# A change to a kernel

A Trainium2 kernel in raw Bass. Each change is traced through the code before it is run; then its result is given, and at the end why.

## The inputs

From the reference program:

~~~python
D_MODEL = 1024
BATCH = 1
SEQ = 2048
DEPTH = 1
DEC_BATCH = 8
DEC_SEQ = 8
PAST_LEN = 16384
PAGE_SIZE = 128
N_MIXERS = 2
SSM_WIDTH = D_MODEL // 2
SSM_GROUP = 16
SSM_GROUPS = SSM_WIDTH // SSM_GROUP
SSM_STATE = 64
SGU_WIDTH = D_MODEL
SGU_HEADS = 8
SGU_HEAD_DIM = SGU_WIDTH // SGU_HEADS
CHUNK = 128
N_EXPERT_GROUPS = 4
EXPERTS_PER_GROUP = 4
N_EXPERTS = N_EXPERT_GROUPS * EXPERTS_PER_GROUP
TOP_K = 2
D_EXPERT = D_MODEL // 4
EPS = 1e-6
kernel_name = "hybrid_s5_sgu_hmoe_step"
_drawn_inputs = setup_inputs
def setup_inputs(seed: int = 0) -> dict:
    key = jax.random.key(seed)
    ks = jax.random.split(key, 32)
    f32 = jnp.float32
    n = jnp.arange(SSM_STATE, dtype=f32)
    return {
        "x_prompt": _normal(ks[0], (BATCH, SEQ, D_MODEL), 1.0),
        "x_sample": _normal(ks[1], (DEC_BATCH, DEC_SEQ, D_MODEL), 1.0),
        "state_ssm_re": _normal(ks[2], (DEC_BATCH, SSM_GROUPS, SSM_STATE), 0.1),
        "state_ssm_im": _normal(ks[3], (DEC_BATCH, SSM_GROUPS, SSM_STATE), 0.1),
        "norm_mix": 1.0 + _normal(ks[4], (DEPTH, D_MODEL), 0.05),
        "norm_ffn": 1.0 + _normal(ks[5], (DEPTH, D_MODEL), 0.05),
        "norm_final": 1.0 + _normal(ks[6], (D_MODEL,), 0.05),
        "ssm_w_in": _normal(ks[7], (D_MODEL, SSM_WIDTH), D_MODEL ** -0.5),
        "ssm_lambda_re": -0.5 + _normal(ks[8], (SSM_GROUPS, SSM_STATE), 0.01),
        "ssm_lambda_im": math.pi * n[None, :] + _normal(ks[9], (SSM_GROUPS, SSM_STATE), 0.01),
        "ssm_log_step": jax.random.uniform(ks[10], (SSM_GROUPS,), f32, math.log(1e-3), math.log(1e-1)),
        "ssm_b_re": _normal(ks[11], (SSM_GROUPS, SSM_STATE, SSM_GROUP), (2 * SSM_GROUP) ** -0.5),
        "ssm_b_im": _normal(ks[12], (SSM_GROUPS, SSM_STATE, SSM_GROUP), (2 * SSM_GROUP) ** -0.5),
        "ssm_c_re": _normal(ks[13], (SSM_GROUPS, SSM_GROUP, SSM_STATE), (2 * SSM_STATE) ** -0.5),
        "ssm_c_im": _normal(ks[14], (SSM_GROUPS, SSM_GROUP, SSM_STATE), (2 * SSM_STATE) ** -0.5),
        "ssm_d": 1.0 + _normal(ks[15], (SSM_GROUPS, SSM_GROUP), 0.1),
        "ssm_w_out": _normal(ks[16], (SSM_WIDTH, 2 * D_MODEL), SSM_WIDTH ** -0.5),
        "sgu_w_in": _normal(ks[17], (D_MODEL, 2 * SGU_WIDTH), D_MODEL ** -0.5),
        "sgu_norm_g": 1.0 + _normal(ks[18], (SGU_WIDTH,), 0.05),
        "sgu_norm_b": _normal(ks[19], (SGU_WIDTH,), 0.02),
        "sgu_w_s": _normal(ks[20], (SGU_HEADS, CHUNK, CHUNK), CHUNK ** -0.5),
        "sgu_b_s": 1.0 + _normal(ks[21], (SGU_HEADS, CHUNK), 0.1),
        "sgu_w_out": _normal(ks[22], (SGU_WIDTH, D_MODEL), SGU_WIDTH ** -0.5),
        "moe_router_group": _normal(ks[23], (DEPTH, D_MODEL, N_EXPERT_GROUPS), D_MODEL ** -0.5),
        "moe_router_expert": _normal(ks[24], (DEPTH, D_MODEL, N_EXPERTS), D_MODEL ** -0.5),
        "moe_w_gate": _normal(ks[25], (DEPTH, N_EXPERTS, D_MODEL, D_EXPERT), D_MODEL ** -0.5),
        "moe_w_up": _normal(ks[26], (DEPTH, N_EXPERTS, D_MODEL, D_EXPERT), D_MODEL ** -0.5),
        "moe_w_down": _normal(ks[27], (DEPTH, N_EXPERTS, D_EXPERT, D_MODEL), D_EXPERT ** -0.5),
    }
def setup_inputs(seed=0):
    import zlib
    import numpy as np
    out = dict(_drawn_inputs(seed))
    spreads = {}
    factors = {}
    for name, (base, spread) in spreads.items():
        noise = np.random.default_rng([zlib.crc32(name.encode()), seed]).standard_normal(out[name].shape)
        drawn = base * np.exp(spread * noise) if base else spread * noise
        out[name] = jnp.asarray(drawn.astype(out[name].dtype))
    for name, factor in factors.items():
        out[name] = (out[name] * factor).astype(out[name].dtype)
    return out
~~~

## The kernel

This version passes the check below. Parts that the changes do not touch are left out, as marked.

~~~python
from contextlib import ExitStack
import concourse.bass as bass
from concourse import mybir
F32 = mybir.dt.float32
I32 = mybir.dt.int32
U32 = mybir.dt.uint32
F32R = mybir.dt.float32r
ALU = mybir.AluOpType
ACT = mybir.ActivationFunctionType
AX = mybir.AxisListType.X
ds = bass.ds
P = 128
D = 1024
SEQ, DECB, DECS = 2048, 8, 8
L = 8
NCH = DECB + SEQ // L
NP_CH = SEQ // L
NT = NCH * L
KD = D // P
W = 512
G, GC, ST = 32, 16, 64
PR = G // 2
CB = W // P
TT = -(-NT // P)
TF = NT // P
LAST = NT - TF * P
NG, NEG, NE = 4, 4, 16
DE = 256
SLOTS = (2 * NT + NE * (P - 1)) // P
EPS = 1e-6
INV_2PI = 0.15915494309189535
ROUND = 12582912.0
PI_HI, PI_MID, PI_LO = 6.28125, 0.0019350051879882812, 3.0199159819e-07
PI_IN = 3.1415925
RSQRT_SEED = 1597463007.0
EW = KD * 2 * DE + (DE // P) * D
CUTS, UP_CUTS = 3, 2
CW = EW // CUTS
FULL = 2 * NT // P
C_EXP, C_AT, C_NEXT, C_USED = (i * SLOTS for i in range(4))
SKIP = 1
NF = 4
def hybrid_kernel(nc, x_rows, x_cols, s0, par, b_in, c_in, d_in, gmix, gffn, gfin, w_in, w_out, w_route,
                  w_gu, w_dn, y_out, st_out):
    uD = nc.dram_tensor("u_by_step", (L, P, CB, NCH), F32, kind="Internal").ap()
    yD = nc.dram_tensor("y_by_block", (CB, P, 8, NCH), F32, kind="Internal").ap()
    x2D = nc.dram_tensor("x_sums", (NT + P, D), F32, kind="Internal").ap()
    xnD = nc.dram_tensor("x_normed", (NT, D), F32, kind="Internal").ap()
    outer = ExitStack()
    with outer:
        scope = [outer]
        def sb(name, shape, dt=F32):
            return scope[0].enter_context(nc.sbuf_tensor(name, shape, dt))
        def sem(name):
            return outer.enter_context(nc.semaphore(name))
        def cut(ap, n):
            return ap[0:n]
        pbig = outer.enter_context(nc.psum_tensor("pbig", [P, 8, 512], F32))
# ... lines 59 to 71 left out
        scope[0] = umix
        U = sb("U", [P, G, NCH])
        FO = sb("FO", [P, 2, PR, DECB + 1])
        mix = ExitStack()
        scope[0] = mix
        PAR = sb("PAR", [P, 3, PR])
        s0_sb = sb("s0_sb", [P, 2, PR, DECB])
        BC = sb("BC", [P, 4, PR, GC])
# ... lines 80 to 82 left out
        PW = sb("PW", [P, 3, L + 1, PR])
        PH = sb("PH", [P, 2, 8, PR])
        tq = sb("tq", [P, 2, PR * 4])
        BB = sb("BB", [P, 2, PR, GC])
        WT = sb("WT", [P, 2, PR, NP_CH])
        E = sb("E", [P, 2, PR, L * GC])
        CL = sb("CL", [P, 2, PR, (L + 1) * GC])
        T = sb("T", [P, G, L * GC])
        F0 = sb("F0", [P, 2, PR, DECB])
        aonly = ExitStack()
        scope[0] = aonly
# ... lines 94 to 96 left out
        AN = uT[1][:, :, :].rearrange("p b k -> p (b k)")[:, 0:5 * 9 * PR].rearrange("p (f l r) -> p f l r", f=5, l=9)
# ... lines 98 to 105 left out
        scope[0] = bonly
# ... lines 107 to 109 left out
        ES = [sb(f"ES{b}", [P, 2, P]) for b in range(2)]
        NS = [sb(f"NS{b}", [P, 2, P]) for b in range(2)]
        TS = [sb(f"TS{b}", [P, 2, P]) for b in range(2)]
        MZ = [sb(f"MZ{b}", [P, 2, 2, P]) for b in range(2)]
# ... lines 114 to 118 left out
        scope[0] = cst
# ... lines 120 to 129 left out
        xnT = sb("xnT", [P, KD, P])
        ssq = sb("ssq", [P, TT])
        nv = sb("nv", [P, 8])
        nvi = sb("nvi", [P, 2], I32)
        cst.close()
        umix.close()
        dst = ExitStack()
        scope[0] = dst
        R3 = [sb(f"R3{i}", [P, TT, 4]) for i in range(10)]
        R1 = [sb(f"R1{i}", [P, TT]) for i in range(12)]
        L4 = sb("L4", [P, TT, NG, NEG])
        E1 = sb("E1", [P, TT, NG, NEG])
        E2 = sb("E2", [P, TT, NG, NEG])
        EE = sb("EE", [P, TT, NG, NEG])
# ... lines 144 to 149 left out
        tei = sb("tei", [P, 2, NE], I32)
        desc = sb("desc", [P, 4])
        iot = sb("iot", [P, P])
        tokid = sb("tokid", [P, TT])
        si = sb("si", [P, 2, 2, TT], I32)
        sf = sb("sf", [P, 2, 2, TT])
        oh_lo = [sb(f"oh_lo{b}", [P, P]) for b in range(4)]
        oh_hi = [sb(f"oh_hi{b}", [P, 2, SLOTS]) for b in range(4)]
        cw = sb("cw", [P, 2, TT])
        slot_i = sb("slot_i", [P, 2, TT], I32)
        vals = sb("vals", [P, 2, TT, 2])
        spare = sb("spare", [P, 1])
        rowf = sb("rowf", [P, 2, SLOTS])
        cmpe = sb("cmpe", [1, SLOTS, NE])
        eof = sb("eof", [1, 6, SLOTS])
        dst.close()
        est = ExitStack()
        scope[0] = est
        xg = [sb(f"xg{b}", [P, D]) for b in range(2)]
        xgH = [sb(f"xgH{b}", [P, KD, P], F32R) for b in range(2)]
        xgL = [sb(f"xgL{b}", [P, KD, P], F32R) for b in range(2)]
        sl = sb("sl", [P, DE])
        hh = [sb(f"hh{b}", [P, DE]) for b in range(2)]
        hTH = [sb(f"hTH{b}", [P, 2, P], F32R) for b in range(2)]
        hTL = [sb(f"hTL{b}", [P, 2, P], F32R) for b in range(2)]
        yo = [sb(f"yo{b}", [P, D]) for b in range(2)]
        wst = ExitStack()
        scope[0] = wst
        WR = sb("WR", [P, 2 * EW])
        WH = sb("WH", [P, 2 * EW], F32R)
        WL = sb("WL", [P, 2 * EW], F32R)
        wst.close()
        scope[0] = est
        fx = [sb(f"fx{b}", [P, D]) for b in range(NF)]
        fo = [sb(f"fo{b}", [P, D]) for b in range(NF)]
        fss = sb("fss", [P, NF])
        fnv = sb("fnv", [P, 2, NF])
        fj = sb("fj", [P, D])
        est.close()
# ... lines 189 to 195 left out
acc_done spare_set f_in0 f_in1 f_in2 f_in3 f_sq f_out f_st0 f_st1 f_st2 f_st3 dchf f_std""".split()
        S = {n: sem(n) for n in names}
        block = outer.enter_context(nc.Block())
        def steps(eng, n, step):
            step(0, 0)
            step(1, 1)
            with eng.Fori(1, n // 2) as i:
                step(2 * i, 0)
                step(2 * i + 1, 1)
        def early(t, n=2):
            return isinstance(t, int) and t < n
        def used(eng, t):
            return eng.value_load(ctrl[0:1, ds(C_AT + t, 1)], min_val=0, max_val=EW) != SKIP
        class Chain:
            def __init__(self, eng, s):
                self.eng, self.s, self.n = eng, s, 0
            def __call__(self, ins):
                self.n += 1
                ins.then_inc(self.s, 1)
                self.eng.wait_ge(self.s, self.n)
        @block.sync
        def _(sp):
# ... lines 218 to 226 left out
            for j in range(L):
                sp.wait_ge(S["u_evac"], CB * (j + 1))
                if j + 2 < L:
                    sp.wait_ge(S["sq_done"], j + 1)
# ... lines 231 to 236 left out
                if j >= L - 4:
# ... lines 238 to 240 left out
                    for i in range(L):
                        sp.dma_start(T[i * GC:(i + 1) * GC, n * 8:(n + 1) * 8, i * GC:L * GC],
                                     Kp[n % 2][:, :, 0:(L - i) * GC]).then_inc(S["t_in"], 16)
            sp.wait_ge(S["um_done"], CB * L)
            sp.wait_ge(S["tabs_ready"], 1)
            sp.wait_ge(S["t_in"], 16 * L * 4)
            sp.dma_start(w2[:, :, :], w_out).then_inc(S["wout_in"], 16)
            for cb in range(CB):
                sp.wait_ge(S["gelu_done"], 8 * (cb + 1))
                sp.dma_start(yD[cb], U[:, cb * 8:(cb + 1) * 8, :]).then_inc(S["y_stored"], 16)
                if cb == CB - 1:
                    sp.wait_ge(S["fo_done"], 2 * PR)
                    sp.wait_ge(S["y_done"], G)
                sp.wait_ge(S["y_stored"], 16 * (cb + 1))
                for g in range(8):
                    sp.dma_start(U[g * GC:(g + 1) * GC, cb * 8:(cb + 1) * 8, :],
                                 yD[cb].rearrange("(i c) g k -> g c i k", c=GC)[g]).then_inc(S["y_in"], 16)
            sp.dma_start(st_out, FO[:, :, :, :]).then_inc(S["st_stored"], 16)
            def c_load(t, b, rows=P):
                if not early(t):
                    sp.wait_ge(S["x2_done"], t - 1)
                sp.dma_start(cut(xr[b], rows)[:, :], x_rows[ds(t * P, rows), :]).then_inc(S[f"xr_in{b}"], 16)
            def c_store(t, b, rows=P):
                sp.wait_ge(S["x2_done"], t + 1)
                sp.dma_start(x2D[ds(t * P, rows), :], cut(x2[b], rows)[:, :]).then_inc(S[f"x2_st{b}"], 16)
                sp.wait_ge(S["xn_done"], t + 1)
                sp.dma_start(xnD[ds(t * P, rows), :], cut(xn[b], rows)[:, :]).then_inc(S[f"xn_st{b}"], 16)
# ... lines 268 to 277 left out
                c_store(2 * i + 1, 1)
                c_load(2 * i + 3, 1)
            c_store(TF - 2, 0)
            c_load(TF, 0, LAST)
            c_store(TF - 1, 1)
            c_store(TF, 0, LAST)
            sp.wait_ge(S["ctl_done"], 1)
            for e in range(NE):
                if e >= 1:
                    sp.wait_ge(S["wts"], 32 * e)
                if e >= 2:
                    sp.wait_ge(S["lo_split"], CUTS * (e - 1))
                at = e % 2 * EW
                sp.dma_start(WR[:, at:at + KD * 2 * DE], w_gu[e]).then_inc(S["wts"], 16)
                sp.dma_start(WR[:, at + KD * 2 * DE:at + EW], w_dn[e]).then_inc(S["wts"], 16)
            def f_load(t, b, rows=P):
                sp.dma_start(cut(fx[b], rows)[:, :], x2D[ds(t * P, rows), :]).then_inc(S[f"f_in{b}"], 16)
            def f_store(t, b, rows=P):
                sp.wait_ge(S["f_out"], t + 1)
                sp.dma_start(y_out[ds(t * P, rows), :], cut(fo[b], rows)[:, :]).then_inc(S[f"f_st{b}"], 16)
# ... lines 298 to 313 left out
        def _(pool):
# ... lines 315 to 325 left out
            def cmul(ore, oim, are, aim, bre, bim, ta, tb):
                ch(pool.tensor_tensor(ta, are, bre, ALU.mult))
                ch(pool.tensor_tensor(ore, aim, bim, ALU.mult))
                ch(pool.tensor_tensor(ore, ta, ore, ALU.subtract))
                ch(pool.tensor_tensor(ta, are, bim, ALU.mult))
                ch(pool.tensor_tensor(oim, aim, bre, ALU.mult))
                ch(pool.tensor_tensor(oim, ta, oim, ALU.add))
            m, hp = L + 1, PR // 2
            def v4(ap):
                return ap.rearrange("p r (d c) -> p r d c", c=GC)
            def over_c(ap, h):
                return ap[:, :, h].rearrange("p d r -> p r d").unsqueeze(3).to_broadcast([P, hp, m, GC])
            def over_d(ap, h):
                return ap[:, h, :].unsqueeze(2).to_broadcast([P, hp, m, GC])
            for h in (slice(0, hp), slice(hp, PR)):
# ... lines 341 to 372 left out
            pool.memset(p1[:, 0:1], 0.0).then_inc(S["tabs_ready"], 1)
            pool.wait_ge(S["um_done"], CB * L)
            pool.wait_ge(S["u_evac"], CB * L)
            pool.wait_ge(S["u_stored"], 16 * L)
            pool.wait_ge(S["t_in"], 16 * L * 4)
# ... lines 378 to 380 left out
            def b_copy_e(r, b):
                if not early(r):
                    pool.wait_ge(S["tr_done"], r - 1)
                pool.tensor_copy(ES[b][:, :, :], E[:, :, ds(r, 1), :].rearrange("p a o k -> p a (o k)")).then_inc(S["es_done"], 1)
            def b_copy(r, b):
                if not early(r):
                    pool.wait_ge(S["y_done"], 2 * r - 2)
                pool.tensor_copy(NS[b][:, :, :], CL[:, :, ds(r, 1), GC:(L + 1) * GC].rearrange("p a o k -> p a (o k)")).then_inc(S["cp_done"], 1)
                pool.tensor_copy(TS[b][:, :, :], T[:, ds(2 * r, 2), :]).then_inc(S["cp_done"], 1)
                pool.tensor_copy(Sp[b][:, :, 0:DECB], s0_sb[:, :, ds(r, 1), :].rearrange("p a o k -> p a (o k)")).then_inc(S["cp_done"], 1)
# ... lines 391 to 399 left out
            for b in range(2):
                b_copy(PR - 2 + b, b)
            pool.wait_ge(S["y_in"], 16 * CB * 8)
            yflat = U[:, :, :].rearrange("p (b i) k -> p b (i k)", b=CB)
            def c_copy(t, b, rows=P):
                if not early(t):
                    pool.wait_ge(S["ys_lo"], t - 1)
                pool.tensor_copy(ys[b][:, :, 0:rows], yflat[:, :, ds(t * P, rows)]).then_inc(S["ys_done"], 1)
# ... lines 408 to 412 left out
            for b in range(2):
                pool.wait_ge(S[f"xn_st{b}"], 16 * (TF // 2 + 1 - b))
                pool.wait_ge(S[f"x2_st{b}"], 16 * (TF // 2 + 1 - b))
            pool.iota(iot[:, :], [[1, P]], base=0, channel_multiplier=0, allow_small_or_imprecise_dtypes=True).then_inc(S["d_iota"], 1)
            pool.iota(tokid[:, :], [[P, TT]], base=1, channel_multiplier=1, allow_small_or_imprecise_dtypes=True).then_inc(S["d_iota"], 1)
            pool.iota(spare[:, :], [[0, 1]], base=NT + 1, channel_multiplier=1, allow_small_or_imprecise_dtypes=True).then_inc(S["d_iota"], 1)
            pool.iota(desc[:, :], [[-1, 4]], base=4, channel_multiplier=0, allow_small_or_imprecise_dtypes=True).then_inc(S["d_iota"], 1)
            pool.wait_ge(S["ctl_done"], 1)
            def gather(t):
                if t >= 2:
                    pool.wait_ge(S["xgt_done"], 2 * t - 2)
                pool.indirect_dma_start(xg[t % 2][:, :], None, xnD,
                                        bass.IndirectOffsetOnAxis(ap=token_of[:, t:t + 1], axis=0)).then_inc(S[f"gat{t % 2}"], 16)
            def scatter(t):
                pool.wait_ge(S["dn_evac"], t + 1)
                if t >= 1:
                    pool.wait_ge(S["acc_done"], 16 * t)
                pool.indirect_dma_start(x2D, bass.IndirectOffsetOnAxis(ap=sum_of[:, t:t + 1], axis=0), yo[t % 2][:, :], None,
                                        compute_op=ALU.add).then_inc(S["acc_done"], 16)
            def if_used(transfer, t):
                if t < FULL:
                    transfer(t)
                else:
                    with pool.If(used(pool, t)):
                        transfer(t)
# ... lines 438 to 444 left out
        def _(act):
# ... lines 446 to 453 left out
            def a_step(j, b):
                i = j // 2 if isinstance(j, int) else None
                act.wait_ge(S[f"x_in{b}"], 8 * (j - b) + 16)
                if not (isinstance(j, int) and j == 0):
                    act.wait_ge(S["red_done"], j)
                act.activation(sq[:, :, :], xT[b][:, :, :], ACT.Square).then_inc(S["sq_done"], 1)
                act.wait_ge(S["var_done"], j + 1)
                act.activation(rst[b][:, :], rst[b][:, :], ACT.Sqrt).then_inc(S["std_done"], 1)
            def k_out(n):
                act.wait_ge(S["k_done"], n + 1)
                if n >= 2:
                    act.wait_ge(S["t_in"], 16 * L * (n - 1))
                for h in range(2):
                    act.activation(Kp[n % 2][:, :, :].rearrange("c (r h) k -> c r h k", h=2)[:, :, h, :],
                                   pbig[0:GC, 6 + h, :].rearrange("p (g k) -> p g k", g=4), ACT.Copy).then_inc(S["k_evac"], 1)
            for j in range(L):
                a_step(j, j % 2)
# ... lines 471 to 473 left out
            def b_mz(r, b):
                act.wait_ge(S["tr_done"], r + 1)
                if not early(r):
                    act.wait_ge(S["v_done"], r - 1)
                tr = pbig[:, 4, 0:2 * P].rearrange("p (a m) -> p a m", a=2)
                act.activation(MZ[b][:, 0, :, 0:ST], tr[:, :, 0:ST], ACT.Copy).then_inc(S["mz_done"], 1)
                act.activation(MZ[b][:, 1, :, ST:P], tr[:, :, ST:P], ACT.Copy).then_inc(S["mz_done"], 1)
            def b_gelu(r):
                for g in range(2):
                    act.wait_ge(S["y_done"], 2 * r + g + 1)
                    act.activation(U[:, ds(2 * r + g, 1), :].rearrange("p o k -> p (o k)"), pbig[:, 5 + g, 0:NCH],
                                   ACT.Gelu_apprx_tanh).then_inc(S["gelu_done"], 1)
# ... lines 486 to 494 left out
                for b in range(2):
                    b_gelu(2 * i + b)
            b_gelu(PR - 2)
            b_gelu(PR - 1)
            act.wait_ge(S["wout_in"], 16)
            act.wait_ge(S["gelu_done"], G)
            act.wait_ge(S["y_stored"], 16 * CB)
            for n in (2, 3, 0, 1):
                c = slice(n * 512, (n + 1) * 512)
                act.activation(w2H[:, :, c], w2[:, :, c], ACT.Copy).then_inc(S["w2_hi"], 1)
            def c_y_hi(t, b, rows=P):
                act.wait_ge(S["ys_done"], t + 1)
                if not early(t):
                    act.wait_ge(S["a_done"], 4 * t - 4)
                act.activation(ysH[b][:, :, 0:rows], ys[b][:, :, 0:rows], ACT.Copy).then_inc(S["ys_hi"], 1)
            def c_gate(t, b, rows=P):
                if not early(t, 1):
                    act.wait_ge(S["x2_done"], t)
                for n in range(2):
                    act.wait_ge(S["a_done"], 4 * t + 3 + n)
                    act.activation(sg[0:rows, n * 512:(n + 1) * 512], pbig[0:rows, 2 + n, :], ACT.Sigmoid).then_inc(S["sig_done"], 1)
                act.wait_ge(S["x2_done"], t + 1)
                act.activation(junk[0:rows, :], x2[b][0:rows, :], ACT.Square, accum_out=ssq[0:rows, ds(t, 1)]).then_inc(S["ssq_done"], 1)
            def c_turned(t, rows=P):
                for n in range(2):
                    act.wait_ge(S["xt_done"], 2 * t + n + 1)
                    if n == 0 and not early(t, 1):
                        act.wait_ge(S["rl_done"], t)
                    act.activation(xnT[:, 4 * n:4 * n + 4, 0:rows],
                                   pbig[:, 4 + n, :].rearrange("p (a m) -> p a m", a=4)[:, :, 0:rows], ACT.Copy).then_inc(S["xt_evac"], 1)
            def c_routed(t, rows=P):
                act.wait_ge(S["rl_done"], t + 1)
                act.activation(logit[0:rows, ds(t, 1), :].rearrange("p o k -> p (o k)"), pbig[0:rows, 6, 0:20], ACT.Copy).then_inc(S["rl_evac"], 1)
            c_y_hi(0, 0)
            c_y_hi(1, 1)
# ... lines 530 to 554 left out
            c_turned(TF, LAST)
            c_routed(TF, LAST)
            act.wait_ge(S["exp_in"], 1)
            act.activation(R3[1][:, :, :], R3[0][:, :, :], ACT.Exp).then_inc(S["exp_d"], 1)
            act.wait_ge(S["exp_in"], 2)
            act.activation(R1[5][:, :], R1[4][:, :], ACT.Exp).then_inc(S["exp_d"], 1)
            act.wait_ge(S["ctl_done"], 1)
            def e_x(s, b):
                if not early(s):
                    act.wait_ge(S["gu_done"], s - 1)
                for n in range(2):
                    act.wait_ge(S["xgt_done"], 2 * s + n + 1)
                    act.activation(xgH[b][:, 4 * n:4 * n + 4, :], pbig[:, 4 + n, :].rearrange("p (a m) -> p a m", a=4), ACT.Copy).then_inc(S["xgt_evac"], 1)
            def e_silu(s, b):
                act.wait_ge(S["gu_done"], s + 1)
                if not early(s, 1):
                    act.wait_ge(S["h_done"], s)
                act.activation(sl[:, :], pbig[:, 6, 0:DE], ACT.Silu).then_inc(S["sl_done"], 1)
            def e_y(s, b, maybe=False):
                if maybe:
                    with act.If(used(act, s)):
                        e_y_out(s, b)
                    with act.Else():
                        act.wait_ge(S["dn_done"], s + 2)
                        act.wait_ge(S["dn_evac"], s)
                        act.nop().then_inc(S["dn_evac"], 1)
                else:
                    e_y_out(s, b)
            def e_y_out(s, b):
                act.wait_ge(S["dn_done"], s + 2)
                if not early(s):
                    act.wait_ge(S["acc_done"], 16 * s - 16)
                act.wait_ge(S["ctl_done"], 1)
                act.activation(yo[b][:, :].rearrange("p (a m) -> p a m", a=2), pbig[:, 0:2, :], ACT.Copy,
                               scale=cw_of[:, ds(s, 1)]).then_inc(S["dn_evac"], 1)
            def e_word(s):
                return act.value_load(ctrl[0:1, ds(C_NEXT + s, 1)], min_val=0, max_val=EW)
            def e_split(s, to, part):
                with act.If(to != SKIP):
                    if part == 0:
                        e = act.value_load(ctrl[0:1, ds(C_EXP + s, 1)], min_val=0, max_val=NE - 1)
                        act.wait_ge(S["wts"], e * 32 + 64)
                    if not early(s, 1):
                        act.wait_ge(S["dn_done"] if part else S["gu_done"], s + part)
                    act.wait_ge(S["ctl_done"], 1)
                    for c in (range(UP_CUTS), range(UP_CUTS, CUTS))[part]:
                        act.activation(WH[:, ds(to + c * CW, CW)], WR[:, ds(to + c * CW, CW)], ACT.Copy).then_inc(S["hi_split"], 1)
            act.wait_ge(S["wts"], 32)
            for c in range(CUTS):
                act.activation(WH[:, c * CW:(c + 1) * CW], WR[:, c * CW:(c + 1) * CW], ACT.Copy).then_inc(S["hi_split"], 1)
            def e_act(s, b, to, ahead=True, last=False, maybe=False):
                then = None
                if not last:
                    e_split(s, to, 0)
                e_silu(s, b)
                if not last:
                    e_x(s + 1, 1 - b)
                    if ahead:
                        then = e_word(s + 1)
                if not early(s, 1):
                    e_y(s - 1, 1 - b, maybe)
                if not last:
                    e_split(s, to, 1)
                return then
# ... lines 619 to 621 left out
            def four(i, maybe):
                to = e_word(4 * i + 2)
                for n in range(2, 6):
                    to = e_act(4 * i + n, n % 2, to, ahead=n < 5, maybe=maybe)
# ... lines 626 to 634 left out
            def f_norm(t, b, rows=P):
                act.wait_ge(S[f"f_in{b}"], 16 * (t // NF) + 16 if isinstance(t, int) else 4 * (t - b) + 16)
                act.activation(fj[0:rows, :], fx[b][0:rows, :], ACT.Square, accum_out=fss[0:rows, b:b + 1]).then_inc(S["f_sq"], 1)
                act.wait_ge(S["f_sq"], t + 1)
                if not early(t, NF):
                    act.wait_ge(S["f_out"], t - NF + 1)
                act.activation(fnv[0:rows, 0, b:b + 1], fss[0:rows, b:b + 1], ACT.Sqrt, scale=1.0 / D,
                               bias=epsc[0:rows, 0:1]).then_inc(S["f_std"], 1)
# ... lines 643 to 649 left out
        def _(pe):
            def k_groups(n):
                pe.wait_ge(S["cl_ready"], 1)
                if n >= 1:
                    pe.wait_ge(S["k_evac"], 2 * n)
                for h in range(2):
                    for q in range(4):
                        r = 4 * n + q
                        for a in range(2):
                            mm = pe.matmul(pbig[0:GC, 6 + h, q * P:(q + 1) * P], BB[h * ST:(h + 1) * ST, a, r, :],
                                           CL[h * ST:(h + 1) * ST, a, r, 0:L * GC], start=(a == 0), stop=(a == 1))
                mm.then_inc(S["k_done"], 1)
            pe.wait_ge(S["w_scaled"], KD)
            pe.wait_ge(S["c_pool"], 1)
# ... lines 664 to 696 left out
            def b_out(r, b):
                pe.wait_ge(S["cp_done"], 3 * r + 3)
                pe.wait_ge(S["sp_done"], 2 * r + 2)
                for g in range(2):
                    if not early(r, 1):
                        pe.wait_ge(S["gelu_done"], 2 * r - 1 + g)
                    h = g * ST
                    out = pbig[:, 5 + g, 0:NCH]
                    pe.matmul(out, TS[b][:, g, :], U[:, ds(2 * r + g, 1), :].rearrange("p o k -> p (o k)"), start=True, stop=False)
                    pe.matmul(out, NS[b][h:h + ST, 0, :], Sp[b][h:h + ST, 0, 0:NCH], start=False, stop=False)
                    pe.matmul(out, NS[b][h:h + ST, 1, :], Sp[b][h:h + ST, 1, 0:NCH], start=False, stop=True).then_inc(S["y_done"], 1)
# ... lines 708 to 720 left out
            def c_proj(t, b, ns, rows=P):
                if 2 in ns:
                    pe.wait_ge(S["ys_lo"], t + 1)
                for n in ns:
# ... lines 725 to 728 left out
                    for k in range(CB):
# ... lines 730 to 732 left out
                        mm = pe.matmul(pbig[0:rows, n, :], ysL[b][:, k, 0:rows], w2H[:, k, c], start=False, stop=(k == CB - 1))
                    mm.then_inc(S["a_done"], 1)
            def c_turn(t, b, rows=P):
                pe.wait_ge(S["xn_done"], t + 1)
                for n in range(2):
                    if not early(t, 1):
                        pe.wait_ge(S["xt_evac"], 2 * t - 1 + n)
                    for k in range(4):
                        mm = pe.transpose(pbig[:, 4 + n, k * P:k * P + rows], xn[b][0:rows, (4 * n + k) * P:(4 * n + k + 1) * P],
                                          ident[0:rows, 0:rows])
                    mm.then_inc(S["xt_done"], 1)
            def c_logit(t, rows=P):
                pe.wait_ge(S["xt_evac"], 2 * t + 2)
                if not early(t, 1):
                    pe.wait_ge(S["rl_evac"], t)
                for k in range(KD):
                    mm = pe.matmul(pbig[0:rows, 6, 0:20], xnT[:, k, 0:rows], wr_sb[:, k, :], start=(k == 0), stop=(k == KD - 1))
                mm.then_inc(S["rl_done"], 1)
            def c_step(t, b, rows=P, prev=2):
                c_proj(t, b, (2, 3), rows)
                if prev > 1:
                    c_logit(t - 2)
                c_proj(t, b, (0, 1), rows)
                if prev > 0:
                    c_turn(t - 1, 1 - b)
# ... lines 758 to 763 left out
            c_logit(TF - 1)
            c_turn(TF, 0, LAST)
            c_logit(TF, LAST)
            pe.wait_ge(S["d_ready"], 1)
            pe.matmul(pbig[:, 0, 0:TT * NE], upper[:, :], EE[:, :, :, :].rearrange("p t g e -> p (t g e)"), start=True, stop=True)
            pe.matmul(pbig[:, 1, 0:TT * NE], ones[:, :], EE[:, :, :, :].rearrange("p t g e -> p (t g e)"), start=True, stop=True).then_inc(S["cnt_done"], 1)
            for n in range(2 * TT):
                pe.wait_ge(S["one_hot_done"], n + 1)
                mm = pe.matmul(pbig[:, 2, 0:2 * SLOTS], oh_lo[n % 4][:, :], oh_hi[n % 4][:, :, :].rearrange("p a s -> p (a s)"), start=(n == 0), stop=(n == 2 * TT - 1))
                mm.then_inc(S["tbl_done"], 1)
            pe.wait_ge(S["ctl_done"], 1)
            pe.nop().then_inc(S["dn_done"], 1)
            def e_turn(s, b, at=None):
                if at is None:
                    e_turn_rows(s, b)
                else:
                    with pe.If(at != SKIP):
                        e_turn_rows(s, b)
                    with pe.Else():
                        pe.wait_ge(S["xgt_lo"], 2 * s)
                        pe.nop().then_inc(S["xgt_done"], 2)
            def e_turn_rows(s, b):
                pe.wait_ge(S[f"gat{b}"], 8 * (s - b) + 16)
                for n in range(2):
                    if not early(s, 1):
                        pe.wait_ge(S["xgt_evac"], 2 * s - 1 + n)
                        pe.wait_ge(S["xgt_lo"], 2 * s - 1 + n)
                    for k in range(4):
                        mm = pe.transpose(pbig[:, 4 + n, k * P:(k + 1) * P], xg[b][:, (4 * n + k) * P:(4 * n + k + 1) * P], ident[:, :])
                    mm.then_inc(S["xgt_done"], 1)
            def e_up(s, b, off, e, maybe):
                pe.wait_ge(S["xgt_evac"], 2 * s + 2)
                if not early(s, 1):
                    pe.wait_ge(S["h_done"], s)
                pe.wait_ge(S["lo_split"], e * CUTS + UP_CUTS)
                pe.wait_ge(S["ctl_done"], 1)
                if maybe:
                    with pe.If(off != SKIP):
# ... lines 802 to 806 left out
            def e_up_products(s, b, off):
                for k in range(KD):
                    w = ds(off + k * 2 * DE, 2 * DE)
                    pe.matmul(pbig[:, 6, :], xgH[b][:, k, :], WH[:, w], start=(k == 0), stop=False)
                    pe.matmul(pbig[:, 6, :], xgH[b][:, k, :], WL[:, w], start=False, stop=False)
                pe.wait_ge(S["xgt_lo"], 2 * s + 2)
                for k in range(KD):
                    mm = pe.matmul(pbig[:, 6, :], xgL[b][:, k, :], WH[:, ds(off + k * 2 * DE, 2 * DE)], start=False, stop=(k == KD - 1))
                mm.then_inc(S["gu_done"], 1)
            def e_hturn(s, b):
                pe.wait_ge(S["h_done"], s + 1)
                if not early(s, 1):
                    pe.wait_ge(S["ht_evac"], s)
                for k in range(2):
                    mm = pe.transpose(pbig[:, 7, k * P:(k + 1) * P], hh[b][:, k * P:(k + 1) * P], ident[:, :])
                mm.then_inc(S["ht_done"], 1)
            def e_down(s, b, off, e, maybe):
                pe.wait_ge(S["ht_evac"], s + 1)
                if not early(s, 1):
                    pe.wait_ge(S["dn_evac"], s)
                pe.wait_ge(S["lo_split"], e * CUTS + CUTS)
                pe.wait_ge(S["ctl_done"], 1)
                if maybe:
                    with pe.If(off != SKIP):
# ... lines 831 to 835 left out
            def e_down_products(s, b, off):
                for n in range(2):
                    for k in range(2):
                        w = ds(off + (KD * 2 * DE + k * D + n * 512), 512)
                        pe.matmul(pbig[:, n, :], hTH[b][:, k, :], WH[:, w], start=(k == 0), stop=False)
                        pe.matmul(pbig[:, n, :], hTH[b][:, k, :], WL[:, w], start=False, stop=False)
                        mm = pe.matmul(pbig[:, n, :], hTL[b][:, k, :], WH[:, w], start=False, stop=(k == 1))
                mm.then_inc(S["dn_done"], 1)
            def words(s):
                return (pe.value_load(ctrl[0:1, ds(C_AT + s, 1)], min_val=0, max_val=EW),
                        pe.value_load(ctrl[0:1, ds(C_EXP + s, 1)], min_val=0, max_val=NE - 1))
            def e_step(s, b, before, last=False, maybe=False, turned=False):
                now = words(s)
                if before and not turned:
                    e_hturn(s - 1, 1 - b)
                e_up(s, b, *now, maybe)
                if not last:
                    e_turn(s + 1, 1 - b, words(s + 1)[0] if maybe else None)
                if before:
                    e_down(s - 1, 1 - b, *before, maybe)
                return now
# ... lines 857 to 859 left out
            def four(i, maybe):
                now = words(4 * i + 1)
                for n in range(2, 6):
                    now = e_step(4 * i + n, n % 2, now, maybe=maybe, turned=maybe and n == 2)
# ... lines 864 to 876 left out
        def _(dve):
# ... lines 878 to 906 left out
            def cmul(ore, oim, are, aim, bre, bim, ta, tb):
                ch(tt(ta, are, bre, ALU.mult))
                ch(tt(tb, aim, bim, ALU.mult))
                ch(tt(ore, ta, tb, ALU.subtract))
                ch(tt(ta, are, bim, ALU.mult))
                ch(tt(tb, aim, bre, ALU.mult))
                ch(tt(oim, ta, tb, ALU.add))
# ... lines 914 to 919 left out
                def bc(a):
                    return PW[:, a, lo:lo + 1, :].to_broadcast([P, lo, PR])
# ... lines 922 to 1000 left out
                    dve.tensor_copy(FO[:, :, ds(r, 1), DECB:DECB + 1].rearrange("p a o k -> p a (o k)"), Sp[b][:, :, NCH:NCH + 1]).then_inc(S["fo_done"], 2)
# ... lines 1002 to 1010 left out
            def c_y_lo(t, b, rows=P):
                dve.wait_ge(S["ys_hi"], t + 1)
                tt(ysL[b][:, :, 0:rows], ys[b][:, :, 0:rows], ysH[b][:, :, 0:rows].bitcast(F32), ALU.subtract).then_inc(S["ys_lo"], 1)
            NC = 12
            def c_mix(t, b, rows=P):
                at = [0]
                def lk(ins):
                    at[0] += 1
                    ins.then_inc(S["dchc"], 1)
                    dve.wait_ge(S["dchc"], NC * t + at[0])
# ... lines 1021 to 1056 left out
            def b4(ap):
                return ap.unsqueeze(2).to_broadcast(n3)
            def first_max(oh, src, mx, ta):
                dch(dve.tensor_reduce(mx, src, AX, ALU.max))
                dch(tt(ta, src, b4(mx), ALU.is_equal))
                dch(tt(ta, ta, desc[:, :].unsqueeze(1).to_broadcast(n3), ALU.mult))
                dch(dve.tensor_reduce(R1[11][:, :], ta, AX, ALU.max))
                dch(tt(oh, ta, b4(R1[11][:, :]), ALU.is_equal))
# ... lines 1065 to 1112 left out
            for c, EX in enumerate((E1, E2)):
                ef = EX[:, :, :, :].rearrange("p t g e -> p t (g e)")
                dch(tt(ef, ef, spos[:, :, :], ALU.mult))
                dch(dve.tensor_reduce(R1[8 + c][:, :], ef, AX, ALU.add))
                dch(ts(slot_i[:, c, :], R1[8 + c][:, :], -1.0, None, ALU.add))
                dch(ts(si[:, c, 0, :], slot_i[:, c, :], 7, None, ALU.arith_shift_right))
                dch(ts(si[:, c, 1, :], slot_i[:, c, :], P - 1, None, ALU.bitwise_and))
                dch(dve.tensor_copy(vals[:, c, :, 0], tokid[:, :]))
                dch(dve.tensor_copy(vals[:, c, :, 1], cw[:, c, :]))
            dch(dve.tensor_copy(sf[:, :, :, :], si[:, :, :, :]))
            for n in range(2 * TT):
                c, t = n % 2, n // 2
                if n >= 4:
                    dve.wait_ge(S["tbl_done"], n - 3)
                dch(ts(oh_lo[n % 4][:, :], iot[:, :], sf[:, c, 1, t:t + 1], None, ALU.is_equal))
                stt(oh_hi[n % 4][:, :, :], iot[:, 0:SLOTS].unsqueeze(1).to_broadcast([P, 2, SLOTS]), sf[:, c, 0, t:t + 1],
                    vals[:, c, t, :].unsqueeze(2).to_broadcast([P, 2, SLOTS]), ALU.is_equal, ALU.mult).then_inc(S["one_hot_done"], 1)
            dch(tt(cmpe[:, :, :], cum[0:1, :].unsqueeze(1).to_broadcast([1, SLOTS, NE]), iot[0:1, 0:SLOTS].unsqueeze(2).to_broadcast([1, SLOTS, NE]), ALU.is_le))
            e_ = eof[:, 0, :]
            dch(dve.tensor_reduce(e_, cmpe[:, :, :], AX, ALU.add))
            dch(ts(e_, e_, float(NE - 1), None, ALU.min))
            def word(c):
                return ctrl[:, c:c + SLOTS]
# ... lines 1136 to 1140 left out
            dch(ts(n_, word(C_AT), -float(EW), float(EW - SKIP), ALU.mult, ALU.add))
            dch(tt(n_, n_, f_, ALU.mult))
            dch(ts(word(C_NEXT), n_, float(SKIP), None, ALU.add))
            dch(ts(n_, iot[0:1, 0:SLOTS], cum[0:1, NE - 1:NE], float(SKIP - EW), ALU.is_ge, ALU.mult))
            dch(stt(word(C_AT), word(C_AT), float(EW), n_, ALU.mult, ALU.add))
            dch(dve.tensor_copy(ctrl[:, C_USED:C_USED + 1], cum[0:1, NE - 1:NE]))
            dve.wait_ge(S["tbl_done"], 2 * TT)
            held = pbig[:, 2, 0:SLOTS]
            dch(ts(token_of[:, :], held, 1.0, -1.0, ALU.max, ALU.add))
            dch(ts(rowf[:, 0, :], held, 0.0, spare[:, 0:1], ALU.is_equal, ALU.mult))
            dch(stt(rowf[:, 1, :], held, -1.0, rowf[:, 0, :], ALU.add, ALU.add))
            dch(dve.tensor_copy(sum_of[:, :], rowf[:, 1, :]))
            dch(dve.tensor_copy(cw_of[:, :], pbig[:, 2, SLOTS:2 * SLOTS]))
            dve.nop().then_inc(S["ctl_done"], 1)
            def e_x_lo(s, b):
                for n in range(2):
                    dve.wait_ge(S["xgt_evac"], 2 * s + n + 1)
                    if n == 0 and not early(s):
                        dve.wait_ge(S["gu_done"], s - 1)
                    tt(xgL[b][:, 4 * n:4 * n + 4, :], pbig[:, 4 + n, :].rearrange("p (a m) -> p a m", a=4),
                       xgH[b][:, 4 * n:4 * n + 4, :].bitcast(F32), ALU.subtract).then_inc(S["xgt_lo"], 1)
            def e_h(s, b):
                dve.wait_ge(S["sl_done"], s + 1)
                if not early(s):
                    dve.wait_ge(S["ht_done"], s - 1)
                tt(hh[b][:, :], sl[:, :], pbig[:, 6, DE:2 * DE], ALU.mult).then_inc(S["h_done"], 1)
            def e_ht(s, b):
                dve.wait_ge(S["ht_done"], s + 1)
                if not early(s):
                    dve.wait_ge(S["dn_done"], s)
                ht = pbig[:, 7, 0:2 * P].rearrange("p (a m) -> p a m", a=2)
                dve.tensor_copy(hTH[b][:, :, :], ht).then_inc(S["dche"], 1)
                dve.wait_ge(S["dche"], s + 1)
                tt(hTL[b][:, :, :], ht, hTH[b][:, :, :].bitcast(F32), ALU.subtract).then_inc(S["ht_evac"], 1)
            def e_word(s):
                return dve.value_load(ctrl[0:1, ds(C_NEXT + s, 1)], min_val=0, max_val=EW)
            def e_split(s, to, part):
                with dve.If(to != SKIP):
                    e = dve.value_load(ctrl[0:1, ds(C_EXP + s, 1)], min_val=0, max_val=NE - 1)
                    for c in (range(UP_CUTS), range(UP_CUTS, CUTS))[part]:
                        dve.wait_ge(S["hi_split"], e * CUTS + (CUTS + c + 1))
                        dve.wait_ge(S["ctl_done"], 1)
                        w = ds(to + c * CW, CW)
                        tt(WL[:, w], WR[:, w], WH[:, w].bitcast(F32), ALU.subtract).then_inc(S["lo_split"], 1)
            for c in range(CUTS):
                dve.wait_ge(S["hi_split"], c + 1)
                w = ds(c * CW, CW)
                tt(WL[:, w], WR[:, w], WH[:, w].bitcast(F32), ALU.subtract).then_inc(S["lo_split"], 1)
            e_x_lo(0, 0)
            def e_step(s, b, to, ahead=True, last=False):
                then = None
                if not last:
                    e_split(s, to, 0)
                e_h(s, b)
                if not last:
                    e_x_lo(s + 1, 1 - b)
                    if ahead:
                        then = e_word(s + 1)
                e_ht(s, b)
                if not last:
                    e_split(s, to, 1)
                return then
            to = e_step(0, 0, e_word(0))
            e_step(1, 1, to, ahead=False)
            def four(i):
                to = e_word(4 * i + 2)
                for n in range(2, 6):
                    to = e_step(4 * i + n, n % 2, to, ahead=n < 5)
# ... lines 1209 to 1216 left out
            def f_scale(t, b, rows=P):
                dve.wait_ge(S["f_std"], t + 1)
                dve.reciprocal(fnv[0:rows, 1, b:b + 1], fnv[0:rows, 0, b:b + 1]).then_inc(S["dchf"], 1)
                dve.wait_ge(S["dchf"], t + 1)
                if not early(t, NF):
                    dve.wait_ge(S[f"f_st{b}"], 16 * (t // NF) if isinstance(t, int) else 4 * (t - b))
                stt(fo[b][0:rows, :], fx[b][0:rows, :], fnv[0:rows, 1, b:b + 1], gl_b[0:rows, :], ALU.mult, ALU.mult).then_inc(S["f_out"], 1)
            for b in range(NF):
                f_scale(b, b)
# ... lines 1226 to 1229 left out
def kernel(**inputs):
# ... lines 1231 to 1234 left out
    def order(p, s):
        rows = np.concatenate([s.reshape(NCH - NP_CH, L, -1), p.reshape(NP_CH, L, -1)], 0)
        return np.ascontiguousarray(rows.transpose(1, 0, 2))
    def states(x):
        x = x.reshape(x.shape[:-2] + (PR, 2, ST))
        x = np.moveaxis(x, (-2, -1, -3), (0, 1, 2))
        x = x.reshape((P, PR) + x.shape[3:])
        return x
# ... lines 1243 to 1248 left out
    def chans(v):
        return v.reshape(PR, 2, ST, GC).transpose(1, 2, 0, 3).reshape(P, PR, GC)
# ... lines 1251 to 1266 left out
    ins = {k: nc.dram_tensor(f"in_{k}", v.shape, mybir.dt.from_np(v.dtype), kind="ExternalInput").ap()
           for k, v in arrays.items()}
    y_out = nc.dram_tensor("out_y", (NT, D), F32, kind="ExternalOutput").ap()
    st_out = nc.dram_tensor("out_st", (P, 2, PR, DECB + 1), F32, kind="ExternalOutput").ap()
# ... lines 1271 to 1280 left out
~~~

## The check

Each version is built for the chip and then run in the instruction-level simulator with its race detector on. The run must end, and the outputs must be finite and agree with the reference within bounds. A version can fail by a data race, a semaphore race, a deadlock, NaN or inf, wrong values, a read of memory that it has not written, or a refusal by the build. The simulator fills memory that was never written with NaN and refuses most reads of bytes that still belong to an earlier tile. The race detector takes semaphore waits and drains, with what follows from them, as order. Queue order serves between TensorE's matmuls and transposes, except in the row-tile case below; on another engine it does not order a compute instruction's write after an earlier compute instruction's read, whatever the distance. It also counts as data races, when nothing orders them, two engines on one PSUM bank and 32-partition quadrant, reads included; two matmuls from different row tiles of one tiling mode into one bank and quadrant; and two Pool instructions in which different Q7 cores both read or both write the same 16 partitions, the cores being counted from each operand's start partition. A wait on an engine's compute instruction covers its earlier compute instructions. Most reads of SBUF or PSUM bytes last written under another tensor's name are refused, padding included.

## Change 1, to the kernel above

~~~diff
--- before.py
+++ after.py
@@ -133,6 +133,11 @@
         nvi = sb("nvi", [P, 2], I32)
         cst.close()
         umix.close()
+        wst = ExitStack()
+        scope[0] = wst
+        WR = sb("WR", [P, 2 * EW])
+        WH = sb("WH", [P, 2 * EW], F32R)
+        WL = sb("WL", [P, 2 * EW], F32R)
         dst = ExitStack()
         scope[0] = dst
         R3 = [sb(f"R3{i}", [P, TT, 4]) for i in range(10)]
@@ -153,14 +158,13 @@
         tokid = sb("tokid", [P, TT])
         si = sb("si", [P, 2, 2, TT], I32)
         sf = sb("sf", [P, 2, 2, TT])
-        oh_lo = [sb(f"oh_lo{b}", [P, P]) for b in range(4)]
-        oh_hi = [sb(f"oh_hi{b}", [P, 2, SLOTS]) for b in range(4)]
+        oh_lo = sb("oh_lo", [P, 2, TT, P])
+        oh_hi = sb("oh_hi", [P, 2, TT, 2, SLOTS])
         cw = sb("cw", [P, 2, TT])
         slot_i = sb("slot_i", [P, 2, TT], I32)
-        vals = sb("vals", [P, 2, TT, 2])
         spare = sb("spare", [P, 1])
         rowf = sb("rowf", [P, 2, SLOTS])
-        cmpe = sb("cmpe", [1, SLOTS, NE])
+        cmpe = oh_hi[0:1, 0, 0:SLOTS * NE // (2 * SLOTS), :, :].rearrange("p t a s -> p (t a s)").rearrange("p (s e) -> p s e", e=NE)
         eof = sb("eof", [1, 6, SLOTS])
         dst.close()
         est = ExitStack()
@@ -173,12 +177,9 @@
         hTH = [sb(f"hTH{b}", [P, 2, P], F32R) for b in range(2)]
         hTL = [sb(f"hTL{b}", [P, 2, P], F32R) for b in range(2)]
         yo = [sb(f"yo{b}", [P, D]) for b in range(2)]
-        wst = ExitStack()
-        scope[0] = wst
-        WR = sb("WR", [P, 2 * EW])
-        WH = sb("WH", [P, 2 * EW], F32R)
-        WL = sb("WL", [P, 2 * EW], F32R)
+        est.close()
         wst.close()
+        est = ExitStack()
         scope[0] = est
         fx = [sb(f"fx{b}", [P, D]) for b in range(NF)]
         fo = [sb(f"fo{b}", [P, D]) for b in range(NF)]
@@ -281,7 +282,7 @@
             c_load(TF, 0, LAST)
             c_store(TF - 1, 1)
             c_store(TF, 0, LAST)
-            sp.wait_ge(S["ctl_done"], 1)
+            sp.wait_ge(S["d_iota"], 4)
             for e in range(NE):
                 if e >= 1:
                     sp.wait_ge(S["wts"], 32 * e)
@@ -417,6 +418,10 @@
             pool.iota(tokid[:, :], [[P, TT]], base=1, channel_multiplier=1, allow_small_or_imprecise_dtypes=True).then_inc(S["d_iota"], 1)
             pool.iota(spare[:, :], [[0, 1]], base=NT + 1, channel_multiplier=1, allow_small_or_imprecise_dtypes=True).then_inc(S["d_iota"], 1)
             pool.iota(desc[:, :], [[-1, 4]], base=4, channel_multiplier=0, allow_small_or_imprecise_dtypes=True).then_inc(S["d_iota"], 1)
+            for c in range(CUTS):
+                pool.wait_ge(S["hi_split"], c + 1)
+                w = slice(c * CW, (c + 1) * CW)
+                pool.tensor_tensor(WL[:, w], WR[:, w], WH[:, w].bitcast(F32), ALU.subtract).then_inc(S["lo_split"], 1)
             pool.wait_ge(S["ctl_done"], 1)
             def gather(t):
                 if t >= 2:
@@ -498,7 +503,7 @@
             b_gelu(PR - 1)
             act.wait_ge(S["wout_in"], 16)
             act.wait_ge(S["gelu_done"], G)
-            act.wait_ge(S["y_stored"], 16 * CB)
+            act.wait_ge(S["fo_done"], 2 * PR)
             for n in (2, 3, 0, 1):
                 c = slice(n * 512, (n + 1) * 512)
                 act.activation(w2H[:, :, c], w2[:, :, c], ACT.Copy).then_inc(S["w2_hi"], 1)
@@ -558,6 +563,9 @@
             act.activation(R3[1][:, :, :], R3[0][:, :, :], ACT.Exp).then_inc(S["exp_d"], 1)
             act.wait_ge(S["exp_in"], 2)
             act.activation(R1[5][:, :], R1[4][:, :], ACT.Exp).then_inc(S["exp_d"], 1)
+            act.wait_ge(S["wts"], 32)
+            for c in range(CUTS):
+                act.activation(WH[:, c * CW:(c + 1) * CW], WR[:, c * CW:(c + 1) * CW], ACT.Copy).then_inc(S["hi_split"], 1)
             act.wait_ge(S["ctl_done"], 1)
             def e_x(s, b):
                 if not early(s):
@@ -599,9 +607,6 @@
                     act.wait_ge(S["ctl_done"], 1)
                     for c in (range(UP_CUTS), range(UP_CUTS, CUTS))[part]:
                         act.activation(WH[:, ds(to + c * CW, CW)], WR[:, ds(to + c * CW, CW)], ACT.Copy).then_inc(S["hi_split"], 1)
-            act.wait_ge(S["wts"], 32)
-            for c in range(CUTS):
-                act.activation(WH[:, c * CW:(c + 1) * CW], WR[:, c * CW:(c + 1) * CW], ACT.Copy).then_inc(S["hi_split"], 1)
             def e_act(s, b, to, ahead=True, last=False, maybe=False):
                 then = None
                 if not last:
@@ -767,9 +772,11 @@
             pe.wait_ge(S["d_ready"], 1)
             pe.matmul(pbig[:, 0, 0:TT * NE], upper[:, :], EE[:, :, :, :].rearrange("p t g e -> p (t g e)"), start=True, stop=True)
             pe.matmul(pbig[:, 1, 0:TT * NE], ones[:, :], EE[:, :, :, :].rearrange("p t g e -> p (t g e)"), start=True, stop=True).then_inc(S["cnt_done"], 1)
-            for n in range(2 * TT):
-                pe.wait_ge(S["one_hot_done"], n + 1)
-                mm = pe.matmul(pbig[:, 2, 0:2 * SLOTS], oh_lo[n % 4][:, :], oh_hi[n % 4][:, :, :].rearrange("p a s -> p (a s)"), start=(n == 0), stop=(n == 2 * TT - 1))
+            for c in range(2):
+                pe.wait_ge(S["one_hot_done"], c + 1)
+                for t in range(TT):
+                    mm = pe.matmul(pbig[:, 2, 0:2 * SLOTS], oh_lo[:, c, t, :], oh_hi[:, c, t, :, :].rearrange("p a s -> p (a s)"),
+                                   start=(c == 0 and t == 0), stop=(c == 1 and t == TT - 1))
                 mm.then_inc(S["tbl_done"], 1)
             pe.wait_ge(S["ctl_done"], 1)
             pe.nop().then_inc(S["dn_done"], 1)
@@ -1117,16 +1124,18 @@
                 dch(ts(slot_i[:, c, :], R1[8 + c][:, :], -1.0, None, ALU.add))
                 dch(ts(si[:, c, 0, :], slot_i[:, c, :], 7, None, ALU.arith_shift_right))
                 dch(ts(si[:, c, 1, :], slot_i[:, c, :], P - 1, None, ALU.bitwise_and))
-                dch(dve.tensor_copy(vals[:, c, :, 0], tokid[:, :]))
-                dch(dve.tensor_copy(vals[:, c, :, 1], cw[:, c, :]))
             dch(dve.tensor_copy(sf[:, :, :, :], si[:, :, :, :]))
-            for n in range(2 * TT):
-                c, t = n % 2, n // 2
-                if n >= 4:
-                    dve.wait_ge(S["tbl_done"], n - 3)
-                dch(ts(oh_lo[n % 4][:, :], iot[:, :], sf[:, c, 1, t:t + 1], None, ALU.is_equal))
-                stt(oh_hi[n % 4][:, :, :], iot[:, 0:SLOTS].unsqueeze(1).to_broadcast([P, 2, SLOTS]), sf[:, c, 0, t:t + 1],
-                    vals[:, c, t, :].unsqueeze(2).to_broadcast([P, 2, SLOTS]), ALU.is_equal, ALU.mult).then_inc(S["one_hot_done"], 1)
+            for c in range(2):
+                def over(ap, n):
+                    return ap.unsqueeze(2).to_broadcast([P, TT, n])
+                tiles, places = (iot[:, 0:n].unsqueeze(1).to_broadcast([P, TT, n]) for n in (SLOTS, P))
+                tok, wgt = oh_hi[:, c, :, 0, :], oh_hi[:, c, :, 1, :]
+                dch(tt(wgt, tiles, over(sf[:, c, 0, :], SLOTS), ALU.is_equal))
+                dch(tt(tok, wgt, over(tokid[:, :], SLOTS), ALU.mult))
+                dch(tt(wgt, wgt, over(cw[:, c, :], SLOTS), ALU.mult))
+                tt(oh_lo[:, c, :, :], places, over(sf[:, c, 1, :], P), ALU.is_equal).then_inc(S["one_hot_done"], 1)
+            dve.wait_ge(S["one_hot_done"], 2)
+            dve.wait_ge(S["tbl_done"], 1)
             dch(tt(cmpe[:, :, :], cum[0:1, :].unsqueeze(1).to_broadcast([1, SLOTS, NE]), iot[0:1, 0:SLOTS].unsqueeze(2).to_broadcast([1, SLOTS, NE]), ALU.is_le))
             e_ = eof[:, 0, :]
             dch(dve.tensor_reduce(e_, cmpe[:, :, :], AX, ALU.add))
@@ -1144,7 +1153,7 @@
             dch(ts(n_, iot[0:1, 0:SLOTS], cum[0:1, NE - 1:NE], float(SKIP - EW), ALU.is_ge, ALU.mult))
             dch(stt(word(C_AT), word(C_AT), float(EW), n_, ALU.mult, ALU.add))
             dch(dve.tensor_copy(ctrl[:, C_USED:C_USED + 1], cum[0:1, NE - 1:NE]))
-            dve.wait_ge(S["tbl_done"], 2 * TT)
+            dve.wait_ge(S["tbl_done"], 2)
             held = pbig[:, 2, 0:SLOTS]
             dch(ts(token_of[:, :], held, 1.0, -1.0, ALU.max, ALU.add))
             dch(ts(rowf[:, 0, :], held, 0.0, spare[:, 0:1], ALU.is_equal, ALU.mult))
@@ -1182,10 +1191,6 @@
                         dve.wait_ge(S["ctl_done"], 1)
                         w = ds(to + c * CW, CW)
                         tt(WL[:, w], WR[:, w], WH[:, w].bitcast(F32), ALU.subtract).then_inc(S["lo_split"], 1)
-            for c in range(CUTS):
-                dve.wait_ge(S["hi_split"], c + 1)
-                w = ds(c * CW, CW)
-                tt(WL[:, w], WR[:, w], WH[:, w].bitcast(F32), ALU.subtract).then_inc(S["lo_split"], 1)
             e_x_lo(0, 0)
             def e_step(s, b, to, ahead=True, last=False):
                 then = None
~~~

### Trace

1. Hunks in order.
 - Allocation: `WR`, `WH`, `WL` move in front of `dst`; `est` now sits above them.
 - `dst`: `oh_lo` becomes `[P,2,TT,P]`, `oh_hi` becomes `[P,2,TT,2,SLOTS]`, `vals` goes, `cmpe` becomes a view of `oh_hi`.
 - After the expert stage, `est` and `wst` close and a new `est` holds `fx`, `fo`.
 - SP: weight loads wait on `d_iota` 4, not `ctl_done`.
 - Pool: three subtracts make the first `WL` half and increment `lo_split`.
 - ACT: before `w2H`, `y_stored` gives way to `fo_done`; the first three `WH` copies move before `ctl_done`.
 - PE: 34 table matmuls into bank 2, with two waits and two increments.
 - DVE: batched one-hots, waits `tbl_done` 1 and 2, first `WL` subtracts removed.

2. Constants: NCH=264, NT=2112, TT=17, TF=16, LAST=64, SLOTS=6256//128=48, EW=4096+2048=6144, CW=2048. One weight tensor is 12288×4=49152 B, and three are 147456 B.

3. Space. Printed `dst`: 2720+816+4×1088+128+16+512+68+272+272+17408+13056+136+136+4+384+1152=41432 B. With weights this is 188888 B, plus lines 144 to 149 and the outer tensors. The passing version held `est` 39936+147456=187392 B plus the same outer tensors. The Trainium skill's SBUF page gives about 208 KiB=212992 B usable. About 24100 B remain for unseen small tensors. The full total cannot be formed; the printed part leaves room.

4. One-hot values. `wgt` is `iot[0:48] == sf[:,c,0,t]`, shape [128,17,48], with row step 96. `tok` is `wgt*tokid`, then `wgt` becomes `wgt*cw`. The first `dch` finishes before `tok` reads `wgt`, and `tok` finishes before `wgt` is overwritten. These are the two planes that `vals` used to scale. `oh_lo` is `iot == sf[:,c,1,t]`. The broadcasts agree: `over(sf,48)` is [128,17,48], `over(sf,128)` is [128,17,128]. The values are unchanged.

5. Table matmuls. For c=0, PE waits `one_hot_done` 1 and issues t=0..16; only c=0,t=0 has start. c=1 waits 2, and t=16 has stop. Output is 96 columns of bank 2, within 512. Each output sums at most one nonzero entry per slot row, so the changed order does not alter values. `tbl_done` reaches 1 after t=16 of c=0 and 2 after c=1. DVE reads `pbig[:,2]` only after `dve.wait_ge(S["tbl_done"], 2)`. No bank conflict and no lost accumulation.

6. Does `cmpe` destroy a live one-hot? It is `oh_hi[0:1,0,0:8]`, since 768//96=8, and 8×2×48=768=48×16 elements. It lies wholly in c=0 and carries the name `oh_hi`. Its first write follows `one_hot_done` 2 and `tbl_done` 1, so all 17 c=0 reads are complete. PE's c=1 reads are other bytes. The view is contiguous. Closed.

7. Early weight load. U is 33792 B and FO 1152 B, the first `umix` tensors. `WR` offsets 0..49152 cover U, FO and 14208 B of what follows. U's last reads are Pool's `c_copy` and the `yD` stores; Pool's later iotas complete after them, and SP waited on `y_stored`. e=0 fills 0..24576, e=1 fills 24576..49152 and covers FO at 33792. Is the `st_out` DMA over? No printed wait on `st_stored` appears. In the earlier layout `yo[0]`, offsets 31744..35840, already covered FO, so an ordering to ACT must exist; its line is left out, and whether it reaches SP is not printed.

8. Pool iotas now land above 147456. In the printed lines they follow `xn_st` and `x2_st`, and no printed wait shows them behind the last `c_turn` or `c_logit`. Do `iot`, `tokid`, `desc`, `spare` meet `xn` or `xnT`? `desc` begins at least 147456+8016 B in; `spare` is at least 187 KB in. The `cst` tensor order, lines 120 to 129, is left out, so no collision can be shown. The same holds for DVE's first `dst` writes against the last `xn` store. This stays an open risk.

9. First `WH` copies. ACT waits `exp_in` 2, then `wts` 32. Only e=0's two DMAs can give 32, because e=1 waits for 32 before it is issued. `exp_in` follows the last routed logits through DVE, so PE's use of `w2H`, `xn`, `xnT` is over. `WH` covers offsets 49152..98304, clear of `dst`. Deadlock? SP needs `d_iota` only, Pool needs `hi_split`, ACT needs `exp_in` and `wts`; none needs `ctl_done`. No cycle.

10. Pool subtracts. Operands are SBUF, 2048 fp32 elements, no PSUM, which suits GpSimd. `hi_split` c+1 orders `WH`, and ACT's wait on `wts` orders `WR`. `WL` covers 98304..147456, below `dst`; its old readers finished before `exp_in`, which precedes `hi_split` 1.

11. `lo_split` now has two incrementing engines. Pool gives 1..3, DVE's `e_split(0,…)` gives 4 onward. Can DVE's increment meet PE's wait for 2, or SP's wait for 3 at e=2? DVE waits `hi_split` 4, which ACT gives after `wts` 64 and `ctl_done`; nothing there awaits Pool's subtracts. But `e_x_lo(0, 0)` comes first on DVE. It needs `xgt_evac`, hence `xgt_done`, hence PE's `gat0` 16, hence `gather(0)`, which Pool issues after its three subtracts. The gather's descriptors are generated by Q7 cores, which take their work in order. The Trainium skill's GPSIMD page says the cores start a next instruction once each has done its own share, so this is issue order, not a completion wait. In time the gather's round trip and the transposes lie between. Whether the detector accepts that link is the sharpest doubt; no explicit wait on `lo_split` precedes DVE's first one.

12. Later splits. PE's waits e*3+2 and e*3+3 for e≥1 follow DVE increments alone, counts 5 and 6 for e=1. Removing DVE's three leaves the total unchanged. SP e=2 waits 3, overwriting the first half of `WR`; ACT's reads precede `hi_split` 3, which precedes Pool's third subtract.

13. ACT `fo_done` 2*PR=32: each DVE copy into `FO` adds 2 over 16 pairs, and SP already waits for 32. `w2H` is not in U, so the removed `y_stored` wait guarded none of its bytes; U's reload is still guarded by SP's `y_stored` and Pool's `y_in`. The stronger `Sp` ordering costs nothing in correctness.

14. Tail allocation. `fx`, `fo`, `fj`: nine tensors of 4096 B now overlie `WR` instead of lying above the weights. `f_load` writes `fx` by DMA; the last `WR` reads are ACT's and DVE's splits, which precede the final products and `acc_done`. The guarding lines 298 to 313 are left out. Old `fx` overlay met `WR` as well (`fx` began after the first `est` tensors), so a guard for such bytes was already needed.

15. Weighing. Values, counts, shapes and deadlock close. Open are the shared `lo_split` (semaphore race) and overlays whose order is in unprinted lines (data race). Neither is shown to fail: the gather chain separates Pool's three increments from DVE's fourth. The riskiest new access is `WL` by Pool, closed by `hi_split` before it and by the chain through `gat0` after it. The forecast is a narrow pass, with a semaphore race as the main alternative.

Verdict before the run: it passes the check (chance of passing: 57 in 100).

### Result

The version failed with a semaphore race.

~~~text
SemaphoreRace: DVE (I-8016) increments semaphore 189:lo_split from 3 to 4 and is not ordered after SP (I-310)'s wait for it >= 3, which can be met by Pool (I-903) (incremented it to 1), Pool (I-905) (incremented it to 2), Pool (I-907) (incremented it to 3) and also by Pool (I-903) (incremented it to 1), Pool (I-905) (incremented it to 2) and this update: on hardware the wait may pass after either.
~~~

## Trying a fix

Step 11 named this doubt. DVE (I-8016) takes `lo_split` from 3 to 4 unordered after Pool (I-907), so it could replace that third increment in SP (I-310)'s wait for 3. DVE must wait for all `CUTS` Pool increments before its first one.

~~~diff
--- before.py
+++ after.py
@@ -1192,4 +1192,5 @@
                         w = ds(to + c * CW, CW)
                         tt(WL[:, w], WR[:, w], WH[:, w].bitcast(F32), ALU.subtract).then_inc(S["lo_split"], 1)
+            dve.wait_ge(S["lo_split"], CUTS)
             e_x_lo(0, 0)
             def e_step(s, b, to, ahead=True, last=False):
~~~

DVE makes no `lo_split` increment before the new wait, so only Pool's three can meet it. Every DVE increment then follows those that SP's wait for 3 and PE's waits for 2 and 3 count. Pool's subtracts need `hi_split`, which ACT gives before `ctl_done`, so no cycle arises. No bytes move. The remaining risk is a hidden later race in the moved allocations, chiefly around `fx` and `fo`, which overlay `WR` as before. Chance of passing: 88 in 100.

The patched version passed the check.

The run confirms that the added wait removes the semaphore race and that no second fault shows in the simulator; the patched version was not run on a chip. It cures the fault and keeps the whole change. What it gives up is small: `e_x_lo(0, 0)` touches no `lo_split` and now also stands behind Pool's subtracts. The same wait between that line and the first `e_step` would serve as well.

## Why change 1 failed

The check's rule decides: an increment that a wait did not count, and that could replace one it counted, must be ordered after the wait or after the increments it counted. `gat0` reports landed data, not a finished subtract. Before the change DVE made every `lo_split` increment in its own order. Chip harm is unclear: the Trainium skill's GPSIMD page lets a core start its next instruction before the others finish, yet the gather and transposes lie between.

The trace in hindsight. Step 11 asked the right question and then let timing answer it: "In time the gather's round trip and the transposes lie between." It had itself noted "issue order, not a completion wait". Step 15 then treated "the gather chain separates Pool's three increments from DVE's fourth" as closure, though the increment of `gat0` sits on a DMA and does not cover the three subtracts that Pool had merely issued before it. For the same reason its claim that `WL` is closed "by the chain through `gat0` after it" is false: PE's reads of `WL` need its waits on `lo_split`.

Step 12 is too weak as well. "ACT's reads precede `hi_split` 3" protects ACT's read of `WR`, while the reader at risk from SP's reload at e=2 is Pool's third subtract, and that needs a sound wait on `lo_split` 3. Its sentence that PE's waits for e≥1 "follow DVE increments alone" is false: the waits for 5 and 6 also count Pool's three increments. Step 14 says that `fx` and `fo` formerly lay above the weights. They were allocated after `wst.close()`, so they already overlaid them, as the step's own last sentence concedes.

The overlays left open in steps 7, 8 and 14 stand unchanged in the patched version. The passing run reported no race on them, but the order that guards them rests on left-out lines and cannot be confirmed from the printed code.

To carry over. When a change moves some increments of a counting semaphore to another engine, check for every wait that each increment it does not count is ordered after that wait or after the increments that it counts. Here a wait for the first engine's full count, before the second engine's first increment, gives the latter. A path through a DMA that was merely issued after the compute instruction does not carry that instruction's completion.
